# Regrouping the HGRN2 intra-chunk decay levels into three runs and issuing the sample-state updates together

A Trainium2 kernel in Tile, reviewed for correctness before it was run.

## The reference

~~~python
import math
import jax, jax.numpy as jnp
from jax import lax
import numpy as np
D_MODEL = 1024
BATCH = 1
SEQ = 512
DEPTH = 1
DEC_BATCH = 8
DEC_SEQ = 4
PAST_LEN = 4096
PAGE_SIZE = 128
HG_HEADS = 4
HG_DK = 128
HG_DV = 128
HG_CHUNK = 64
MLA_HEADS = 4
QK_NOPE = 128
QK_ROPE = 64
V_DIM = 128
Q_LORA = 768
KV_LORA = 256
ROPE_THETA = 10000.0
Q_BLOCK = 128
D_FF = 2816
EPS = 1e-6
HG_KW = HG_HEADS * HG_DK
HG_WIDTH = HG_HEADS * HG_DV
MLA_WIDTH = MLA_HEADS * V_DIM
MIX_WIDTH = HG_WIDTH + MLA_WIDTH
IN_SIZES = (HG_KW, HG_KW, HG_WIDTH, HG_WIDTH, Q_LORA, KV_LORA, QK_ROPE)
IN_WIDTH = sum(IN_SIZES)
IN_OFFSETS = [int(v) for v in np.cumsum(IN_SIZES)[:-1]]
N_NORMS = 6
kernel_name = "hymba_hgrn2_mla_macaron_step"
def rmsnorm(x, g):
    xf = x.astype(jnp.float32)
    y = xf * lax.rsqrt(jnp.mean(xf * xf, axis=-1, keepdims=True) + EPS)
    return (y * g.astype(jnp.float32)).astype(x.dtype)
def rope(x, pos):
    half = x.shape[-1] // 2
    inv = ROPE_THETA ** (-jnp.arange(half, dtype=jnp.float32) / half)
    ang = pos.astype(jnp.float32)[:, None] * inv[None, :]
    cos = jnp.cos(ang)[:, None, :]
    sin = jnp.sin(ang)[:, None, :]
    xf = x.astype(jnp.float32)
    x1, x2 = xf[..., :half], xf[..., half:]
    out = jnp.concatenate([x1 * cos - x2 * sin, x1 * sin + x2 * cos], axis=-1)
    return out.astype(x.dtype)
def swiglu(x, wg, wu, wd):
    return (jax.nn.silu(x @ wg) * (x @ wu)) @ wd
def hgrn2_chunked(q, k, v, logf, s0):
    B, L, H, DK = q.shape
    DV = v.shape[-1]
    C = math.gcd(L, HG_CHUNK)
    n = L // C
    def chunks(a):
        return a.astype(jnp.float32).reshape(B, n, C, H, a.shape[-1]).transpose(1, 0, 3, 2, 4)
    tril = jnp.tril(jnp.ones((C, C), dtype=bool))
    def step(S, inp):
        qc, kc, vc, gc = inp
        b = jnp.cumsum(gc, axis=-2)
        diff = b[..., :, None, :] - b[..., None, :, :]
        decay = jnp.exp(jnp.where(tril[:, :, None], diff, -jnp.inf))
        A = jnp.einsum('bhtsk,bhsk->bhts', decay * qc[..., :, None, :], kc)
        o = jnp.einsum('bhts,bhsv->bhtv', A, vc) + jnp.einsum('bhtk,bhkv->bhtv', qc * jnp.exp(b), S)
        bl = b[..., -1:, :]
        S_new = jnp.exp(bl[..., 0, :])[..., None] * S + jnp.einsum('bhsk,bhsv->bhkv', kc * jnp.exp(bl - b), vc)
        return S_new, o
    S_fin, o = lax.scan(step, s0.astype(jnp.float32), (chunks(q), chunks(k), chunks(v), chunks(logf)))
    o = o.transpose(1, 0, 3, 2, 4).reshape(B, L, H, DV)
    return o.astype(v.dtype), S_fin.astype(s0.dtype)
def mla_attend(q_lat, q_rope, c_kv, k_rope, q_pos, k_pos):
    B, T = q_lat.shape[:2]
    blk = math.gcd(T, Q_BLOCK)
    nb = T // blk
    scale = 1.0 / math.sqrt(QK_NOPE + QK_ROPE)
    def blocks(a):
        return jnp.moveaxis(a.reshape(B, nb, blk, *a.shape[2:]), 1, 0)
    def one(args):
        ql, qr, qp = args
        s = (jnp.einsum('bqhr,bsr->bhqs', ql, c_kv) + jnp.einsum('bqhd,bsd->bhqs', qr, k_rope)).astype(jnp.float32) * scale
        s = jnp.where(k_pos[None, None, None, :] <= qp[None, None, :, None], s, -jnp.inf)
        p = jax.nn.softmax(s, axis=-1).astype(c_kv.dtype)
        return jnp.einsum('bhqs,bsr->bqhr', p, c_kv)
    out = lax.map(one, (blocks(q_lat), blocks(q_rope), q_pos.reshape(nb, blk)))
    return jnp.moveaxis(out, 0, 1).reshape(q_lat.shape)
def mixer(u, pos, past_ckv, past_kr, past_pos, s0, lb, w_in, q_norm_g, w_q_up, kv_norm_g, w_kv_up, hg_norm_g, w_out):
    B, T, _ = u.shape
    z = u @ w_in
    hq, hf, hi, hg, cq, ckv, kr = jnp.split(z, IN_OFFSETS, axis=-1)
    f = lb + (1.0 - lb) * jax.nn.sigmoid(hf.astype(jnp.float32))
    logf = jnp.log(f)
    k = 1.0 - f
    q = jax.nn.silu(hq)
    heads = lambda a, d: a.reshape(B, T, HG_HEADS, d)
    o_h, s_fin = hgrn2_chunked(heads(q, HG_DK), heads(k, HG_DK), heads(hi, HG_DV), heads(logf, HG_DK), s0)
    o_h = rmsnorm(o_h, hg_norm_g) * jax.nn.silu(heads(hg, HG_DV))
    cq = rmsnorm(cq, q_norm_g)
    qh = jnp.einsum('btc,chd->bthd', cq, w_q_up)
    q_nope = qh[..., :QK_NOPE]
    q_r = rope(qh[..., QK_NOPE:], pos)
    c_kv = rmsnorm(ckv, kv_norm_g)
    k_r = rope(kr[:, :, None, :], pos)[:, :, 0, :]
    w_uk = w_kv_up[..., :QK_NOPE]
    w_uv = w_kv_up[..., QK_NOPE:]
    q_lat = jnp.einsum('bthd,rhd->bthr', q_nope, w_uk)
    keys_c = jnp.concatenate([past_ckv, c_kv], axis=1)
    keys_r = jnp.concatenate([past_kr, k_r], axis=1)
    k_pos = jnp.concatenate([past_pos, pos])
    o_lat = mla_attend(q_lat, q_r, keys_c, keys_r, pos, k_pos)
    o_m = jnp.einsum('bthr,rhv->bthv', o_lat, w_uv)
    o = jnp.concatenate([o_h.reshape(B, T, HG_WIDTH), o_m.reshape(B, T, MLA_WIDTH)], axis=-1)
    return o @ w_out, c_kv, k_r, s_fin
def layer(h, pos, past_ckv, past_kr, past_pos, s0, lb, norm_g, wg, wu, wd,
          w_in, q_norm_g, w_q_up, kv_norm_g, w_kv_up, hg_norm_g, w_out):
    h = h + 0.5 * rmsnorm(swiglu(rmsnorm(h, norm_g[0]), wg[0], wu[0], wd[0]), norm_g[1])
    m, c_kv, k_r, s_fin = mixer(rmsnorm(h, norm_g[2]), pos, past_ckv, past_kr, past_pos, s0, lb,
                                w_in, q_norm_g, w_q_up, kv_norm_g, w_kv_up, hg_norm_g, w_out)
    h = h + rmsnorm(m, norm_g[3])
    h = h + 0.5 * rmsnorm(swiglu(rmsnorm(h, norm_g[4]), wg[1], wu[1], wd[1]), norm_g[5])
    return h, c_kv, k_r, s_fin
def setup_inputs(seed: int = 0) -> dict:
    key = jax.random.key(seed)
    ks = jax.random.split(key, 20)
    n_pages = PAST_LEN // PAGE_SIZE
    n_used = DEC_BATCH * n_pages
    n_pool = (5 * n_used) // 4
    nrm = lambda k, shape, s: jax.random.normal(k, shape, dtype=jnp.float32) * s
    page_table = jax.random.permutation(ks[5], n_pool)[:n_used].reshape(DEC_BATCH, n_pages).astype(jnp.int32)
    return {
        "x_prompt": nrm(ks[0], (BATCH, SEQ, D_MODEL), 1.0),
        "x_sample": nrm(ks[1], (DEC_BATCH, DEC_SEQ, D_MODEL), 1.0),
        "cache_kv_latent": nrm(ks[2], (DEPTH, n_pool, PAGE_SIZE, KV_LORA), 1.0),
        "cache_k_rope": nrm(ks[3], (DEPTH, n_pool, PAGE_SIZE, QK_ROPE), 1.0),
        "state_hgrn": nrm(ks[4], (DEPTH, DEC_BATCH, HG_HEADS, HG_DK, HG_DV), 0.5),
        "page_table": page_table,
        "hgrn_lb_logits": nrm(ks[6], (DEPTH + 1, HG_KW), 0.5),
        "norm_g": 1.0 + nrm(ks[7], (DEPTH, N_NORMS, D_MODEL), 0.1),
        "w_ffn_gate": nrm(ks[8], (DEPTH, 2, D_MODEL, D_FF), D_MODEL ** -0.5),
        "w_ffn_up": nrm(ks[9], (DEPTH, 2, D_MODEL, D_FF), D_MODEL ** -0.5),
        "w_ffn_down": nrm(ks[10], (DEPTH, 2, D_FF, D_MODEL), D_FF ** -0.5),
        "w_in": nrm(ks[11], (DEPTH, D_MODEL, IN_WIDTH), D_MODEL ** -0.5),
        "q_norm_g": 1.0 + nrm(ks[12], (DEPTH, Q_LORA), 0.1),
        "w_q_up": nrm(ks[13], (DEPTH, Q_LORA, MLA_HEADS, QK_NOPE + QK_ROPE), Q_LORA ** -0.5),
        "kv_norm_g": 1.0 + nrm(ks[14], (DEPTH, KV_LORA), 0.1),
        "w_kv_up": nrm(ks[15], (DEPTH, KV_LORA, MLA_HEADS, QK_NOPE + V_DIM), KV_LORA ** -0.5),
        "hg_norm_g": 1.0 + nrm(ks[16], (DEPTH, HG_DV), 0.1),
        "w_out": nrm(ks[17], (DEPTH, MIX_WIDTH, D_MODEL), MIX_WIDTH ** -0.5),
    }
def reference(x_prompt, x_sample, cache_kv_latent, cache_k_rope, state_hgrn, page_table,
              hgrn_lb_logits, norm_g, w_ffn_gate, w_ffn_up, w_ffn_down, w_in, q_norm_g, w_q_up,
              kv_norm_g, w_kv_up, hg_norm_g, w_out):
    Bp, Tp, _ = x_prompt.shape
    Bs, Ts, _ = x_sample.shape
    past_len = page_table.shape[1] * cache_kv_latent.shape[2]
    pos_p = jnp.arange(Tp, dtype=jnp.int32)
    pos_s = past_len + jnp.arange(Ts, dtype=jnp.int32)
    past_pos_s = jnp.arange(past_len, dtype=jnp.int32)
    empty_pos = jnp.zeros((0,), dtype=jnp.int32)
    lb_all = jnp.cumsum(jax.nn.softmax(hgrn_lb_logits.astype(jnp.float32), axis=0), axis=0)
    hp, hs = x_prompt, x_sample
    ckv_p, kr_p, st_p, ckv_s, kr_s, st_s = [], [], [], [], [], []
    for l in range(DEPTH):
        w = (lb_all[l], norm_g[l], w_ffn_gate[l], w_ffn_up[l], w_ffn_down[l], w_in[l], q_norm_g[l],
             w_q_up[l], kv_norm_g[l], w_kv_up[l], hg_norm_g[l], w_out[l])
        hp, c1, r1, s1 = layer(hp, pos_p,
                               jnp.zeros((Bp, 0, KV_LORA), hp.dtype), jnp.zeros((Bp, 0, QK_ROPE), hp.dtype),
                               empty_pos, jnp.zeros((Bp, HG_HEADS, HG_DK, HG_DV), hp.dtype), *w)
        past_c = cache_kv_latent[l][page_table].reshape(Bs, past_len, KV_LORA)
        past_r = cache_k_rope[l][page_table].reshape(Bs, past_len, QK_ROPE)
        hs, c2, r2, s2 = layer(hs, pos_s, past_c, past_r, past_pos_s, state_hgrn[l], *w)
        ckv_p.append(c1); kr_p.append(r1); st_p.append(s1)
        ckv_s.append(c2); kr_s.append(r2); st_s.append(s2)
    return (hp, hs, jnp.stack(ckv_p), jnp.stack(kr_p), jnp.stack(st_p),
            jnp.stack(ckv_s), jnp.stack(kr_s), jnp.stack(st_s))
_drawn_inputs = setup_inputs
def setup_inputs(seed=0):
    import zlib
    import numpy as np
    out = dict(_drawn_inputs(seed))
    spreads = {}
    factors = {'cache_k_rope': 3.51, 'q_norm_g': 3.498}
    for name, (base, spread) in spreads.items():
        noise = np.random.default_rng([zlib.crc32(name.encode()), seed]).standard_normal(out[name].shape)
        drawn = base * np.exp(spread * noise) if base else spread * noise
        out[name] = __import__('jax').numpy.asarray(drawn.astype(out[name].dtype))
    for name, factor in factors.items():
        out[name] = (out[name] * factor).astype(out[name].dtype)
    return out
~~~

## The kernel before

This version passed the check below.

Parts that the change does not touch are left out, as marked.

~~~python
import numpy as np
from contextlib import nullcontext, ExitStack, contextmanager
import concourse.bass as bass
import concourse.tile as tile
from concourse import mybir
from concourse._compat import with_exitstack
F32 = mybir.dt.float32
F32R = mybir.dt.float32r
BF16 = mybir.dt.bfloat16
I32 = mybir.dt.int32
U8 = mybir.dt.uint8
AF = mybir.ActivationFunctionType
ALU = mybir.AluOpType
AX = mybir.AxisListType
P = 128
D = 1024
KD = D // P
TP = 512
NB = 8
NT = 4
TS = NB * NT
T = TP + TS
HS = (256, T - 256)
HM = max(HS)
W2 = T // 2
WARM = 2
PACE = 0.75
DFF = 2816
NF = DFF // P
FCH = (((0, 6), (6, 6), (12, 6), (18, 4)), ((0, 6), (6, 6), (12, 5), (17, 5)))
NH = 4
R = 256
RD = 64
QL = 768
KQ = QL // P
PAST = 4096
PAGE = 128
NPG = PAST // PAGE
ROWS = 8
NBLK = PAST * NB // (P * ROWS)
EPS = 1e-6
SCALE = 1.0 / float(np.sqrt(192.0))
NEG = -1e30
STAG = 5
PJ = (0, 0, 0, 0, 4, 4, 2, 1)
DP = 6
LAG, BEG = 2, 0
PJ0, LOOK = 4, 1
W1 = (5, 7)
NPS, PRT = {"ps": 2, "po": 1, "pm": 1, "acc": 4}, "ps"
CYC = ("ps", "po", "ps", "pm")
W0 = 0
JOBS = (0, 1, 2, 6, 7, 8, 3, 4, 5)
CQ, NST = (0, 0, 0, 3, 1), 3
FILL = (13, (7, 8, 9), (1, 2, 3, 4), 4)
PTB, PEB, QNB = 2, 3, 1
LEP, LXP, EB, XB = (), (), 2, 2
PAT = (2, 2, 2, 2, 2, 2, 2, 3, 4, 2, 2, 3, 2)
PATL = (2, 1, 2, 1, 2, 1, 2, 2, 3, 1, 1, 2, 1)
NW, WX = 2, 2
NDEC = 100
JS = ((8, 9), (0, 1), (2, 3), (4, 5), (6, 7))
KHB = 3
LEVELS = (32, 16, 8, 4, 2, 1)
CH = 64
C_ID, C_COS, C_SIN, C_RST, C_CAUS, C_NEW, C_VB, C_P8, C_S4, C_SL = np.cumsum([0, 128, T, T, T, 128, TS, 2, 1, 32]).tolist()
C_SH = C_SL + 16
C_W = C_SH + 2 * TS
V_QG, V_KVG, V_HGG, V_LB = 48, 54, 56, 57
V_N = 65
def _constants():
    cf = np.zeros((P, C_W), np.float32)
    p = np.arange(P)
    cf[:, C_ID : C_ID + P] = np.eye(P, dtype=np.float32)
    pos = np.concatenate([np.arange(TP), PAST + np.tile(np.arange(NT), NB)]).astype(np.float32)
    half = RD // 2
    inv = np.power(np.float32(10000.0), -np.arange(half, dtype=np.float32) / np.float32(half)).astype(np.float32)
    ang = pos[None, :] * inv[p % half][:, None]
    cf[:, C_COS : C_COS + T] = np.cos(ang)
    cf[:, C_SIN : C_SIN + T] = np.sin(ang) * np.where(p % RD < half, -1.0, 1.0)[:, None]
    t = np.arange(T)
    cf[:, C_RST : C_RST + T] = np.where(t < TP, t % CH != 0, t % NT != 0)[None, :]
    cf[:, C_CAUS : C_CAUS + P] = np.where(p[None, :] <= p[:, None], 0.0, NEG)
    qb, qt = p // (NT * NH), (p // NH) % NT
    s = np.arange(TS)
    ok = (s[None, :] // NT == qb[:, None]) & (s[None, :] % NT <= qt[:, None])
    cf[:, C_NEW : C_NEW + TS] = np.where(ok, 0.0, NEG)
    cf[:, C_VB : C_VB + 2] = p[:, None] % TS // NT == 2 * (p[:, None] // TS) + np.arange(2)[None, :]
    for r in range(2):
        cf[:, C_SH + r * TS : C_SH + (r + 1) * TS] = (p[:, None] % TS == s[None, :]) & (s[None, :] // NT == 4 * r + p[:, None] // TS)
    cf[:, C_P8] = p % 16
    cf[:, C_S4 : C_S4 + 32] = p[:, None] % 32 == np.arange(32)[None, :]
    cf[:, C_SL : C_SL + 16] = p[:, None] % 16 == np.arange(16)[None, :]
    cm = np.zeros((P, len(LEVELS) + 1, CH), np.float32)
    pc, tc_ = p % CH, np.arange(CH)
    for i, m in enumerate(LEVELS):
        cm[:, i] = (pc[:, None] // (2 * m) == tc_[None, :] // (2 * m)) & (pc[:, None] // m % 2 == 0) & (tc_[None, :] // m % 2 == 1)
    cm[:, len(LEVELS)] = pc[:, None] == tc_[None, :]
    return cf, cm
@with_exitstack
# ... lines 101 to 105 left out
):
    nc = tc.nc
    sb = ctx.enter_context(tc.tile_pool(name="sb", bufs=1))
    act = ctx.enter_context(tc.tile_pool(name="act", bufs=1))
    pp = ctx.enter_context(tc.tile_pool(name="pp", bufs=1, space=bass.MemoryType.PSUM))
    dr = ctx.enter_context(tc.tile_pool(name="dr", bufs=1, space=bass.MemoryType.DRAM))
    cur = [sb]
    nc.scalar.preload_act_table_set("natural_log_exp_and_others")
    halves = (slice(0, HS[0]), slice(HS[0], T))
    even = (slice(0, W2), slice(W2, T))
    BOTH = (0, 1)
    def mk(shape, dt, tag, bufs=1, pool=None):
        return (pool or cur[-1]).tile(shape, dt, name=tag, tag=tag, bufs=bufs)
    @contextmanager
    def scope(name):
        with tc.tile_pool(name=name, bufs=1, reuse_waits="tile") as p_:
            cur.append(p_)
            yield p_
            cur.pop()
    turns = [0]
    def ps(name, tag="ps", own=False):
# ... lines 127 to 129 left out
        return pp.tile([P, 512], F32, name=name, tag=tag, bufs=NPS[tag])
    def f32(ap):
        return ap.bitcast(F32)
    def actslot(name, x, dt=F32, shape=None, n=None):
        return mk(shape or [P, KD, n or HS[x]], dt, name + "ab"[x], pool=act)
    ident = mk([P, P], F32, "ident")
    h = [None, None]
    def hslices(lo, n, parts=halves):
        out = []
        for x in BOTH:
            o = parts[x].start
            a, b = max(lo, o), min(lo + n, parts[x].stop)
            if a < b:
                out.append((x, slice(a - o, b - o), slice(a - lo, b - lo)))
        return out
    def gcol(j):
        return gv[:, j : j + 1]
    def split(hi, lo, src, eng=None):
        nc.scalar.copy(hi, src)
        (eng or nc.vector).tensor_tensor(lo, src, f32(hi), op=ALU.subtract)
    def tmp(tag, n, bufs=2, pool=sb):
        return mk([P, HM], F32, tag, bufs, pool=pool)[:, :n]
    def sumsq(srcs, eng=None):
        n = srcs[0].shape[-1]
        acc = tmp("ssq", n)
        for k, s in enumerate(srcs):
            if k == 0:
                nc.scalar.activation(acc, s, AF.Square)
            else:
                q = tmp("sq1", n)
                nc.scalar.activation(q, s, AF.Square)
                (eng or nc.vector).tensor_tensor(acc, acc, q, op=ALU.add)
        return allsum(acc)
    def allsum(acc):
# ... lines 164 to 167 left out
    def rstd(out, ss, n, r=None):
        t = tmp("rs_t", out.shape[-1])
        if r is None:
            nc.scalar.activation(t, ss, AF.Ln, scale=1.0 / n, bias=epst)
            return nc.scalar.activation(out, t, AF.Exp, scale=-0.5)
        else:
            nc.vector.tensor_tensor(t, r, r, op=ALU.mult)
            nc.vector.scalar_tensor_tensor(t, ss, 1.0 / n, t, op0=ALU.mult, op1=ALU.mult)
            nc.scalar.activation(t, t, AF.Ln, scale=1.0, bias=epst)
            nc.scalar.activation(t, t, AF.Exp, scale=-0.5)
            nc.vector.tensor_tensor(out, t, r, op=ALU.mult)
    def scaled_split(hi, lo, src, g):
        nc.scalar.mul(hi, src, g)
        nc.vector.scalar_tensor_tensor(lo, src, g, f32(hi), op0=ALU.mult, op1=ALU.subtract)
    def parted_u(norm, x):
        n = h[x].shape[-1]
        u = actslot("uh", x, F32R, n=n), actslot("ul", x, F32R, n=n), tmp("rn" + "ab"[x], n, 1)
        def part(ks):
            for k in ks:
                scaled_split(u[0][:, k], u[1][:, k], h[x][:, k], gcol(norm * 8 + k))
        return u, part
# ... lines 189 to 197 left out
    def weight(srcs, kt, staged=False, home=None):
# ... lines 199 to 209 left out
        else:
            wh, wl = home
        n = P // len(srcs)
        for i, s in enumerate(srcs):
            nc.sync.dma_start(w[:, :kt, i * n : (i + 1) * n], s)
        with tc.issue_after(behind[1].ins) if behind[1] is not None else nullcontext():
            nc.scalar.copy(wh[:, :kt], w[:, :kt])
        nc.vector.tensor_tensor(wl[:, :kt], w[:, :kt], f32(wh[:, :kt]), op=ALU.subtract)
        return wh, wl, kt
    def mm3(out, pairs):
        n = 0
        last = 3 * len(pairs) - 1
        for (ah, al), (bh, bl) in pairs:
            for a, b in ((ah, bh), (ah, bl), (al, bh)):
# ... lines 224 to 231 left out
    def gemm_q(wt, act_, step=2):
# ... lines 233 to 235 left out
        for k in range(kt):
            if k and k % step == 0:
                yield
            for i, (a, b) in enumerate(((wh, act_[0]), (wh, act_[1]), (wl, act_[0]))):
                nc.tensor.matmul(acc[:, :n], a[:, k], b[:, k], start=k + i == 0, stop=k == kt - 1 and i == 2)
        return acc[:, :n]
    def gemm_2(wts, act_):
        kt = wts[0][2]
        n = act_[0].shape[-1]
        accs = [ps("acc", "acc")[:, :n] for _ in wts]
        for ks in (range(kt - 1), (kt - 1,)):
            for (wh, wl, _), acc in zip(wts, accs):
                for k in ks:
                    for i, (a, b) in enumerate(((wh, act_[0]), (wh, act_[1]), (wl, act_[0]))):
                        nc.tensor.matmul(acc, a[:, k], b[:, k], start=k + i == 0, stop=k == kt - 1 and i == 2)
            if len(ks) > 1:
# ... lines 252 to 369 left out
    sp = sst.enter_context(tc.tile_pool(name="str", bufs=1, side="right", reuse_waits="tile"))
    UB = [[actslot(n, x, F32R, n=W2) for n in ("uh", "ul")] for x in BOTH]
# ... lines 372 to 376 left out
    def raw_pair(src, f):
        return [raw(src, f + i) for i in range(2)]
    def parts(pair, ks):
        return [t[:, ks] for t in pair]
    lo4, hi4 = slice(0, 4), slice(4, 8)
# ... lines 382 to 394 left out
    def ucol(x, k):
        return [t[:, k % 4] for t in ((B11, B21), (U4, B22))[x][k // 4]]
    def classic(ws, C, x, col=ucol, r=None):
        for i in range(2):
            acc = ps("acc", "acc")[:, :W2]
# ... lines 400 to 485 left out
    U = [None, None]
    hsp = dr.tile([P, KD, T], F32, name="hsp", tag="hsp")
# ... lines 488 to 491 left out
    with scope("ffn0") as pool:
# ... lines 493 to 522 left out
        def seven(w, C, mid=None):
            w1, w2 = w
            S = mk([P, 2, 4, P], F32, "S", 2)
# ... lines 526 to 539 left out
            X, Y, Z = ps("X", "acc")[:, :W2], ps("Y", "acc")[:, :W2], ps("Z")[:, :W2]
# ... lines 541 to 585 left out
        for j in range(NF // 2):
            if j:
                late = G, V
            G, V = (c[:, j % 2] for c in Cq)
# ... lines 590 to 600 left out
            if j:
                H = [mk([P, 2, 2, W2], F32R, n, 3) for n in ("hh", "hl")]
# ... lines 603 to 616 left out
        H = [mk([P, 2, 2, W2], F32R, n, 3) for n in ("hh", "hl")]
        for i in range(2):
            gated(H, G, V, i)
        hs.append(H)
        f0, nf = NF - 6, 6
        if True:
            if True:
                sst.close()
                st = stg.enter_context(tc.tile_pool(name="st", bufs=1, side="right", reuse_waits="tile"))
                h = [actslot("h", x, n=W2) for x in BOTH]
                sacc = {x: tmp("ssm" + "ab"[x], W2, 1, pool) for x in BOTH}
            for grp in ((0, 1), (2,), tuple(range(KD - STAG, KD))):
# ... lines 629 to 632 left out
                accs = {}
                def lastdown(x, d, ks):
                    if (x, d) not in accs:
                        accs[x, d] = ps("acc", "acc")[:, :W2]
                    for k in ks:
                        for n, (p, q) in enumerate(((0, 0), (0, 1), (1, 0))):
                            nc.tensor.matmul(accs[x, d], wts[d][p][:, k], hs[k // 2][q][:, k % 2, x], start=k + n == 0, stop=k == nf - 1 and n == 2)
                late = grp[0] == 0
# ... lines 641 to 644 left out
                for x in BOTH:
                    for d in grp:
                        lastdown(x, d, range(4 if late else 0, nf))
                        acc = accs[x, d]
                        nc.vector.tensor_tensor(mT[x][:, d], mT[x][:, d], acc, op=ALU.add)
                        scale_sq(sacc[x], mT[x], d, gq, 1)
                    if staged:
                        ends.append(post(x, mT[x], sacc[x], None, to_mix))
                        next(ends[-1])
        wcnt[0] += 1
        first_w = []
        for n, i in enumerate(JOBS[:NST]):
            first_w.append(weight([wcols(w_in, 0, KD, 2048 + i * P)], KD, True))
            if n == 0:
                nc.sync.dma_start(h[1], x_t[1])
# ... lines 660 to 662 left out
        for x in BOTH:
            nc.sync.dma_start(hsp[:, :, even[x]], h[x])
    oT = [actslot("m", x) for x in BOTH]
    u4 = {}
    def fetch(x, slot, src):
        h[x] = mk([P, KD, HS[x]], F32, slot, pool=dK if slot == "q0" else act)
        nc.sync.dma_start(h[x], src)
    dK = ctx.enter_context(tc.tile_pool(name="dk", bufs=1))
# ... lines 671 to 674 left out
    def project(x, nxt=None):
# ... lines 676 to 678 left out
        for k in range(KD):
            split(oh[:, k], ol[:, k], oT[x][:, k])
        yield
        mT = actslot("m", x)
# ... lines 683 to 689 left out
    with scope("mix") as mx_:
# ... lines 691 to 699 left out
        def cq(j, a, x):
# ... lines 701 to 703 left out
            if j:
                nc.vector.tensor_tensor(s_q[x], s_q[x], q, op=ALU.add)
        def kvz(j, a, x):
            nc.scalar.copy(zkv[:, j, even[x]], a)
# ... lines 708 to 715 left out
        def some(n):
            for i in [i for _, i in zip(range(n), jobs)]:
                srcs, ev, j = job(i)
                w = weight(srcs, KD)
# ... lines 720 to 730 left out
        for k in range(KD):
            for z, (w, _, _) in zip(zx, first):
                for n, (a, b) in enumerate(((0, 0), (0, 1), (1, 0))):
                    nc.tensor.matmul(z, w[a][:, k], U[1][b][:, k], start=k + n == 0, stop=k == KD - 1 and n == 2)
        for z, (w, ev, j) in zip(zx, first):
            ev(j, z, 1)
        for x in BOTH:
            rstd_u(U[x], x)
        stg.close()
        def rope(dst, src):
# ... lines 741 to 745 left out
            nc.vector.tensor_tensor(dst, src, cosT, op=ALU.mult)
            nc.vector.tensor_tensor(dst, dst, sw, op=ALU.add)
        def hgrn(hd):
            def zcol(z, off):
                w = weight([wcols(w_in, 0, KD, off + hd * P)], KD)
                for x, hs in enumerate(even):
                    a = yield from gemm_q(w, U[x])
                    nc.vector.tensor_tensor(z[:, hs], a, U[x][2], op=ALU.mult)
                    if x == 0:
                        yield
            H = {}
            def four(out, t):
                for g in range(0, P, TS):
                    nc.tensor.matmul(out[g : g + TS, :P], t[:, TP:], ident, start=True, stop=True, skip_group_check=True)
            def pre():
                q = mk([P, T], F32, "g_q", 2)
# ... lines 762 to 770 left out
                sigmoid(f, k)
                nc.vector.tensor_scalar(out=f, in0=f, scalar1=lb1[:, hd : hd + 1], scalar2=lb[:, hd : hd + 1], op0=ALU.mult, op1=ALU.add)
                nc.vector.tensor_scalar(out=k, in0=f, scalar1=-1.0, scalar2=1.0, op0=ALU.mult, op1=ALU.add)
                nc.scalar.activation(f, f, AF.Ln)
                nc.vector.tensor_tensor_scan(b, rst, f, 0.0, op0=ALU.mult, op1=ALU.add)
                yield
                v = mk([P, T], F32, "g_f", 2)
                yield from zcol(v, 1024)
                vn = mk([P, 4, P], F32, "g_vn", 2)
                tp = ps("tp")
                for c in range(4):
                    nc.tensor.transpose(tp[:, c * P : (c + 1) * P], v[:, c * P : (c + 1) * P], ident)
                nc.scalar.copy(vn, tp.rearrange("p (c d) -> p c d", c=4))
                tp = ps("tp")
                four(tp, v)
                vs = mk([P, P], F32, "g_vs", 2)
                nc.scalar.copy(vs, tp[:, :P])
                yield
                gt = gx[:, 2 * (hd % 2) + 1]
                yield from zcol(gt, 1536)
                sg = mk([P, T], F32, "g_sg")
                sigmoid(sg, gt)
                nc.vector.tensor_tensor(gt, gt, sg, op=ALU.mult)
                H.update(q=q, k=k, b=b, vn=vn, vs=vs, gt=gt)
                yield
            def chunks():
                for c in range(4):
                    for e in range(2):
                        yield c, e, slice(e * CH, (e + 1) * CH), slice((2 * c + e) * CH, (2 * c + e + 1) * CH)
            def levels():
                q, k, b = H["q"], H["k"], H["b"]
                A = mk([P, 4, CH], F32, "g_A")
                As = mk([TS, TS], F32, "g_As")
                nc.gpsimd.memset(A, 0.0)
                nc.gpsimd.memset(As, 0.0)
                for l, m in enumerate(LEVELS + (0,)):
                    if m:
                        n = (T if m <= 2 else TP) // (2 * m)
                        E = mk([P, T], F32, "g_E", EB)
                        X = mk([P, T], F32, "g_X", XB)
                        def v4(t):
                            return t[:, : n * 2 * m].rearrange("p (n t m) -> p n t m", t=2, m=m)
                        c_ = v4(b)[:, :, 0, m - 1 : m].broadcast_to([P, n, m])
                        eng = nc.gpsimd if m in LEP else nc.vector
                        eng.tensor_tensor(v4(E)[:, :, 0], c_, v4(b)[:, :, 0], op=ALU.subtract)
                        eng.tensor_tensor(v4(E)[:, :, 1], v4(b)[:, :, 1], c_, op=ALU.subtract)
                        nc.scalar.activation(E[:, : n * 2 * m], E[:, : n * 2 * m], AF.Exp)
                        eng = nc.gpsimd if m in LXP else nc.vector
                        eng.tensor_tensor(v4(X)[:, :, 0], v4(k)[:, :, 0], v4(E)[:, :, 0], op=ALU.mult)
                        eng.tensor_tensor(v4(X)[:, :, 1], v4(q)[:, :, 1], v4(E)[:, :, 1], op=ALU.mult)
                        kx, qx = X, X
                    else:
                        kx, qx = k, q
                    pa = ps("pa")
                    if m:
                        w = CH // (2 * m)
                        def up(t):
                            return t.rearrange("p (n t m) -> p n t m", t=2, m=m)[:, :, 1]
                        for c, e, es, cs in chunks():
                            nc.tensor.matmul(pa[es, c * 32 : (c + 1) * 32].rearrange("p (n m) -> p n m", m=m), kx[:, cs], up(qx[:, cs]), start=True, stop=True, skip_group_check=True)
                        Av = A.rearrange("p c (n t m) -> p c n t m", t=2, m=m)[:, :, :, 1]
                        mv = up(msk[:, l])[:, None].broadcast_to([P, 4, w, m])
                        pv = pa[:, :P].rearrange("p (c n m) -> p c n m", c=4, m=m)
                        nc.vector.copy_predicated(Av, mv, pv)
                    else:
                        for c, e, es, cs in chunks():
                            nc.tensor.matmul(pa[es, c * CH : (c + 1) * CH], kx[:, cs], qx[:, cs], start=True, stop=True, skip_group_check=True)
                        nc.vector.copy_predicated(A, msk[:, l : l + 1, :].broadcast_to([P, 4, CH]), pa[:, : 4 * CH].rearrange("p (c t) -> p c t", c=4))
                    if m <= 2:
                        pa = ps("pa")
                        nc.tensor.matmul(pa[:TS, :TS], kx[:, TP:], qx[:, TP:], start=True, stop=True)
                        nc.vector.copy_predicated(As, msk[:TS, l, :TS], pa[:TS, :TS])
                    yield
                H.update(A=A, As=As)
            def rows(o, out, n, m):
                ss = mk([P, 4], F32, "g_ss", 2)[:m, :n]
                sq = mk([P, P], F32, "g_sq", 2)
                for c in range(n):
                    nc.scalar.activation(sq[:m], o[:m, c * P : (c + 1) * P], AF.Square, accum_out=ss[:, c : c + 1])
                nc.scalar.activation(ss, ss, AF.Ln, scale=1.0 / P, bias=epst[:m])
                nc.scalar.activation(ss, ss, AF.Exp, scale=-0.5)
                nc.vector.tensor_tensor(out, o[:m, : n * P].rearrange("p (c v) -> p c v", c=n), ss[:, :, None].broadcast_to([m, n, P]), op=ALU.mult)
            def tail():
                q, k, b, vn, vs, gt, A, As = (H[n] for n in ("q", "k", "b", "vn", "vs", "gt", "A", "As"))
                eb = mk([P, T], F32, "g_eb")
                nc.scalar.activation(eb, b, AF.Exp)
                nc.vector.tensor_tensor(q, q, eb, op=ALU.mult)
                kd = mk([P, T], F32, "g_E", EB)
                for lo, n, m in ((0, TP // CH, CH), (TP, NB, NT)):
                    bv = b[:, lo : lo + n * m].rearrange("p (n m) -> p n m", m=m)
                    nc.vector.tensor_tensor(kd[:, lo : lo + n * m].rearrange("p (n m) -> p n m", m=m), bv[:, :, m - 1 : m].broadcast_to([P, n, m]), bv, op=ALU.subtract)
                nc.scalar.activation(kd, kd, AF.Exp)
                nc.vector.tensor_tensor(k, k, kd, op=ALU.mult)
                kn = mk([P, 4, P], F32, "g_kn")
                tp = ps("tp")
                for c in range(4):
                    nc.tensor.transpose(tp[:, c * P : (c + 1) * P], k[:, c * P : (c + 1) * P], ident)
                nc.scalar.copy(kn, tp.rearrange("p (c d) -> p c d", c=4))
                tp = ps("tp")
                four(tp, k)
                ks = mk([P, P], F32, "g_ks")
                nc.scalar.copy(ks, tp[:, :P])
                yield
                S0 = mk([P, NB, P], F32, "g_S0")
                nc.sync.dma_start(S0, state[:, hd].rearrange("b k v -> k b v"))
                pS = [ps("pS") for _ in range(2)]
                for c, e, es, cs in chunks():
                    nc.tensor.matmul(pS[e][:, c * P : (c + 1) * P], kn[es, c], vn[es, c], start=True, stop=True, skip_group_check=True)
                Sc = mk([P, 8, P], F32, "g_S")
                nc.vector.tensor_copy(Sc[:, 0], pS[0][:, :P])
                for c, e, es, cs in chunks():
                    i = 2 * c + e
                    if i:
                        nc.vector.scalar_tensor_tensor(Sc[:, i], Sc[:, i - 1], eb[:, cs.stop - 1 : cs.stop], pS[e][:, c * P : (c + 1) * P], op0=ALU.mult, op1=ALU.add)
                o = ps("o")
                for c, e, es, cs in chunks():
                    nc.tensor.matmul(o[es, c * P : (c + 1) * P], A[es, c], vn[es, c], start=c == 0, stop=c == 0, skip_group_check=True)
                nc.sync.dma_start(st_p[hd], Sc[:, 7])
                yield
                for c, e, es, cs in chunks():
                    if c + e:
                        nc.tensor.matmul(o[es, c * P : (c + 1) * P], q[:, cs], Sc[:, 2 * c + e - 1], start=False, stop=True, skip_group_check=True)
                ob = mk([P, 4, P], F32, "g_o")
                rows(o, ob, 4, P)
                oq = ps("oq")
                for r in range(2):
                    for c in range(4):
                        nc.tensor.matmul(oq[c * TS : (c + 1) * TS, r * P : (r + 1) * P], q[:, TP:], S0[:, 4 * r + c], start=True, stop=True, skip_group_check=True)
                oqs = mk([P, 2, P], F32, "g_oq")
                nc.scalar.copy(oqs, oq[:, : 2 * P].rearrange("p (r v) -> p r v", r=2))
                nc.vector.tensor_tensor(S0, S0, eb[:, TP:].rearrange("p (b t) -> p b t", t=NT)[:, :, NT - 1 : NT].broadcast_to([P, NB, P]), op=ALU.mult)
                vb = mk([P, 2, P], F32, "g_vb")
                nc.vector.tensor_tensor(vb, vs[:, None, :].broadcast_to([P, 2, P]), vblk[:, :, None].broadcast_to([P, 2, P]), op=ALU.mult)
                yield
                o = ps("o")
                nc.tensor.matmul(o[:TS, :P], As, vs[:TS], start=True, stop=False, skip_group_check=True)
                for r in range(2):
                    nc.tensor.matmul(o[:TS, :P], sel_s[:, r], oqs[:, r], start=False, stop=r == 1, skip_group_check=True)
                osb = mk([TS, 1, P], F32, "g_os")
                rows(o, osb, 1, TS)
                yield
                tp = ps("tp")
                for c in range(4):
                    nc.tensor.transpose(tp[:, c * P : (c + 1) * P], ob[:, c], ident)
                for x, ts, hs in ((0, slice(0, 2 * P), slice(0, 2 * P)), (1, slice(2 * P, TP), slice(0, 2 * P))):
                    nc.vector.scalar_tensor_tensor(oT[x][:, hd, hs], tp[:, ts], hgc, gt[:, ts], op0=ALU.mult, op1=ALU.mult)
                for r in range(2):
                    pS = [ps("pS") for _ in range(2)]
                    for g in (2 * r, 2 * r + 1):
                        gs = slice(g * TS, (g + 1) * TS)
                        nc.tensor.matmul(pS[g % 2][:, : 2 * P], ks[gs], vb[gs].rearrange("p b d -> p (b d)"), start=True, stop=True)
                    for g in (2 * r, 2 * r + 1):
                        nc.vector.tensor_tensor(S0[:, 2 * g : 2 * g + 2], S0[:, 2 * g : 2 * g + 2], pS[g % 2][:, : 2 * P].rearrange("p (b d) -> p b d", b=2), op=ALU.add)
                    if r == 0:
                        tp = ps("tp")
                        nc.tensor.transpose(tp[:, :TS], osb[:, 0], ident[:TS, :TS])
                        nc.vector.scalar_tensor_tensor(oT[1][:, hd, 2 * P :], tp[:, :TS], hgc, gt[:, TP:], op0=ALU.mult, op1=ALU.mult)
                    yield
                nc.sync.dma_start(st_s[:, hd].rearrange("b k v -> k b v"), S0)
            return pre, levels, tail
        with scope("hg"):
            rst = mk([P, T], F32, "rst")
            nc.scalar.dma_start(rst, cf[:, C_RST : C_RST + T])
            vblk = mk([P, 2], F32, "vblk")
            nc.scalar.dma_start(vblk, cf[:, C_VB : C_VB + 2])
            sel_s = mk([P, 2, TS], F32, "sel_s")
            nc.scalar.dma_start(sel_s, cf[:, C_SH : C_SH + 2 * TS].rearrange("p (r t) -> p r t", r=2))
            hgc = gcol(V_HGG)
            gx = mk([P, 4, T], F32, "ha", pool=act)
            hs_ = [hgrn(hd) for hd in range(NH)]
            for _ in hs_[0][0]():
                pass
            for hd in range(NH):
                nx = hs_[hd + 1][0]() if hd + 1 < NH else some(CQ[hd])
                step = 0
                for ph in hs_[hd][1:]:
                    for _ in ph():
                        for _ in range((PAT if hd + 1 < NH else PATL)[step]):
                            next(nx, None)
                        step += 1
                for _ in nx:
                    pass
        with scope("at2"):
            Vh = mk([P, 4, NH * P], F32R, "Vh")
            Vl = mk([P, 4, NH * P], F32R, "Vl")
            ukT = mk([P, NH, R], F32, "ukT")
            qrh = mk([P, 2, T], F32R, "qrh")
            qrl = mk([P, 2, T], F32R, "qrl")
            Q = [(qh[x], ql[x]) for x in BOTH]
            with scope("kv"):
                wkv = mk([P, 2, 1024], F32, "wkv")
# ... lines 962 to 964 left out
                krT = mk([P, T], F32, "krT")
                for x, hs in enumerate(even):
                    nc.vector.tensor_tensor(krz[:, hs], krz[:, hs], U[x][2], op=ALU.mult)
                for x, hs in enumerate(even):
                    rstd(s_kv[:, hs], sumsq([zc[:, j, hs] for j in range(2)]), R, U[x][2])
                rope(krT, krz)
# ... lines 971 to 981 left out
                for g in range(2):
                    pu = ps("pu")
                    for i in range(2):
                        for j in range(2):
                            nc.tensor.transpose(pu[:, (2 * i + j) * P : (2 * i + j + 1) * P], wk4[:, j, 2 * g + i, :P], ident)
                    nc.scalar.copy(ukT[:, 2 * g : 2 * g + 2], pu.rearrange("p (h r) -> p h r", h=2))
                more(9)
                uv = actslot("ul", 0, F32R, [P, 2, 2, NH * P])
                for j in range(2):
                    split(uv[:, 0, j].rearrange("p (h c) -> p h c", h=NH), uv[:, 1, j].rearrange("p (h c) -> p h c", h=NH), wk4[:, j, :, P:])
                Knh, Knl = (actslot(n, 1, F32R, [P, NH, TP]) for n in ("uh", "ul"))
                def keys(hd):
                    a = ps("acc", "acc")
                    mm3(a, [((uk[:, 0, j, hd], uk[:, 1, j, hd]), (Kh[:, j, :TP], Kl[:, j, :TP])) for j in range(2)])
                    split(Knh[:, hd], Knl[:, hd], a)
                def values(i):
                    a = ps("acc", "acc")
                    ts = slice(i * P, (i + 1) * P)
                    mm3(a, [((Kh[:, j, ts], Kl[:, j, ts]), (uv[:, 0, j], uv[:, 1, j])) for j in range(2)])
                    split(Vh[:, i], Vl[:, i], a)
                for x in BOTH:
                    rstd(s_q[x], allsum(s_q[x]), QL, U[x][2])
                for g in range(2):
                    w = weight([w_qr[2 * g + i] for i in range(2)], KQ)
                    a = [gemm(w, Q[x]) for x in BOTH]
                    qz = mk([P, T], F32, "qz")
                    for x, hs in enumerate(even):
                        nc.vector.tensor_tensor(qz[:, hs], a[x], s_q[x], op=ALU.mult)
                    qr = mk([P, T], F32, "qr")
                    rope(qr, qz)
                    split(qrh[:, g], qrl[:, g], qr)
                    for i in range(2):
                        nc.scalar.copy(qsT[0:RD, 2, :, :, 2 * g + i], qr[i * RD : (i + 1) * RD, TP:].rearrange("p (b t) -> p b t", b=NB))
                    keys(2 * g)
                    keys(2 * g + 1)
                for i in range(4):
                    values(i)
                po = ps("po")
                for j in range(2):
                    nc.tensor.transpose(po[:TS, j * P : (j + 1) * P], ckT[:, j, TP:], ident)
                nc.vector.tensor_copy(cns, po[:TS, :R])
                nc.sync.dma_start(ckv_p, ckT[:, :, :TP])
                nc.sync.dma_start(kr_p, krT[0:RD, :TP])
                nc.sync.dma_start(ckv_s, cns)
                nc.sync.dma_start(kr_s, krT[0:RD, TP:])
                for j in range(2):
                    nc.vector.tensor_copy(kss[:, j], ckT[:, j, TP:])
                nc.vector.tensor_copy(kss[0:RD, 2], krT[0:RD, TP:])
            att = ExitStack()
            att.enter_context(scope("at3"))
# ... lines 1032 to 1050 left out
            def soft(hd, x):
# ... lines 1052 to 1057 left out
                for qt in (q0, q0 + 1):
                    qs = slice(qt * P, (qt + 1) * P)
                    ls = slice((qt - q0) * P, (qt - q0 + 1) * P)
                    N = (qt + 1) * P
                    s = ss[qt] = ps("s")
                    n = 0
                    for j in range(2):
# ... lines 1065 to 1070 left out
                        for a_, b_ in ((0, 0), (0, 1), (1, 0)):
                            nc.tensor.matmul(s[:, :N], qa[a_], ka[b_], start=n == 0, stop=False, skip_group_check=True)
                            n += 1
                    nc.tensor.matmul(s[:, qt * P : N], idb, causb, start=False, stop=True, skip_group_check=True)
                for qt in (q0, q0 + 1):
                    N = (qt + 1) * P
# ... lines 1077 to 1081 left out
                    sm = mk([P, 1], F32, "sm", 2, pool=sb)
                    nc.scalar.activation(pe[:, :N], s[:, :N], AF.Exp, scale=SCALE, bias=mx, accum_out=sm)
                    nc.vector.reciprocal(sm, sm)
                    nc.vector.tensor_scalar_mul(pe[:, :N], pe[:, :N], sm)
                return pes
            def value(hd, x, pes):
# ... lines 1088 to 1090 left out
                for qt in (q0, q0 + 1):
                    tp = ps("tp")
                    for k in range(qt + 1):
                        nc.tensor.transpose(tp[:, k * P : (k + 1) * P], pes[qt][:, k * P : (k + 1) * P], ident)
                    ds = slice((qt - q0) * P, (qt - q0 + 1) * P)
                    split(PTh[:, : qt + 1, ds], PTl[:, : qt + 1, ds], tp.rearrange("p (k t) -> p k t", k=4)[:, : qt + 1])
                o = ps("o")
                n = 0
                hs = slice(hd * P, (hd + 1) * P)
                for k in range(q0 + 2):
                    lo = P if k == q0 + 1 else 0
                    for a_, b_ in ((Vh, PTh), (Vh, PTl), (Vl, PTh)):
                        nc.tensor.matmul(o[:, lo : 2 * P], a_[:, k, hs], b_[:, k, lo:], start=n == 0, stop=n == 3 * q0 + 5, skip_group_check=True)
                        n += 1
                nc.scalar.copy(oT[x][:, NH + hd, : 2 * P], o[:, : 2 * P])
            def decode_prep():
                for j in range(10):
# ... lines 1108 to 1113 left out
            def qsplit(b):
                q = qbd[b % 2]
                bs = slice(b * 16, b * 16 + 16)
                for g in range(4):
                    gs = slice(g * 32, g * 32 + 32)
                    (nc.scalar.copy if g % 2 else nc.vector.tensor_copy)(q[gs, :, g % 2 * 16 : g % 2 * 16 + 16], qrep[gs, :, bs])
            def to_ffn(x):
# ... lines 1121 to 1152 left out
            hs2 = dr.tile([P, KD, HS[0]], F32, name="hs2", tag="hs2")
            osp = dr.tile([P, KD, HS[1]], F32, name="osp", tag="osp")
# ... lines 1155 to 1164 left out
    with scope("dec"):
# ... lines 1166 to 1285 left out
        def decode():
            H = [Half(n) for n in range(NH2)]
# ... lines 1288 to 1462 left out
_OUTS = [
# ... lines 1464 to 1503 left out
def kernel(**inputs):
# ... lines 1505 to 1509 left out
    args = [nc.dram_tensor(n, a.shape, mybir.dt.from_np(a.dtype), kind="ExternalInput").ap() for n, a in arrays.items()]
    for i, shape in enumerate(_OUTS):
        args.append(nc.dram_tensor(f"out_{i}", shape, F32, kind="ExternalOutput").ap())
# ... lines 1513 to 1517 left out
~~~

## The change

The intra-chunk attention of each HGRN2 head was built one decay level at a time, each with its own PSUM tile and a yield. The new code groups the seven levels into three runs. It prepares the scaled operands of the next run before the matmuls of the current one, and packs all chunk scores of a run side by side in one PSUM bank. Scaling now happens in place in the exponent tile, so `g_X` disappears and `g_E` gets four slots. The tail issues the four sample-state products into four banks at once, and the interleaving patterns `PAT` and `PATL` are shortened to match the fewer yields.

~~~diff
--- before.py
+++ after.py
@@ -53,11 +53,11 @@
 JOBS = (0, 1, 2, 6, 7, 8, 3, 4, 5)
 CQ, NST = (0, 0, 0, 3, 1), 3
 FILL = (13, (7, 8, 9), (1, 2, 3, 4), 4)
 PTB, PEB, QNB = 2, 3, 1
-LEP, LXP, EB, XB = (), (), 2, 2
-PAT = (2, 2, 2, 2, 2, 2, 2, 3, 4, 2, 2, 3, 2)
-PATL = (2, 1, 2, 1, 2, 1, 2, 2, 3, 1, 1, 2, 1)
+EB, RUNL = 4, ((32, 16), (8, 4), (2, 1, 0))
+PAT = (5, 5, 4, 3, 4, 2, 2, 5)
+PATL = (4, 4, 3, 2, 3, 1, 1, 3)
 NW, WX = 2, 2
 NDEC = 100
 JS = ((8, 9), (0, 1), (2, 3), (4, 5), (6, 7))
 KHB = 3
@@ -802,45 +802,54 @@
                 A = mk([P, 4, CH], F32, "g_A")
                 As = mk([TS, TS], F32, "g_As")
                 nc.gpsimd.memset(A, 0.0)
                 nc.gpsimd.memset(As, 0.0)
-                for l, m in enumerate(LEVELS + (0,)):
-                    if m:
-                        n = (T if m <= 2 else TP) // (2 * m)
-                        E = mk([P, T], F32, "g_E", EB)
-                        X = mk([P, T], F32, "g_X", XB)
-                        def v4(t):
-                            return t[:, : n * 2 * m].rearrange("p (n t m) -> p n t m", t=2, m=m)
-                        c_ = v4(b)[:, :, 0, m - 1 : m].broadcast_to([P, n, m])
-                        eng = nc.gpsimd if m in LEP else nc.vector
-                        eng.tensor_tensor(v4(E)[:, :, 0], c_, v4(b)[:, :, 0], op=ALU.subtract)
-                        eng.tensor_tensor(v4(E)[:, :, 1], v4(b)[:, :, 1], c_, op=ALU.subtract)
-                        nc.scalar.activation(E[:, : n * 2 * m], E[:, : n * 2 * m], AF.Exp)
-                        eng = nc.gpsimd if m in LXP else nc.vector
-                        eng.tensor_tensor(v4(X)[:, :, 0], v4(k)[:, :, 0], v4(E)[:, :, 0], op=ALU.mult)
-                        eng.tensor_tensor(v4(X)[:, :, 1], v4(q)[:, :, 1], v4(E)[:, :, 1], op=ALU.mult)
-                        kx, qx = X, X
-                    else:
-                        kx, qx = k, q
+                def scaled(m):
+                    n = (T if m <= 2 else TP) // (2 * m)
+                    E = mk([P, T], F32, "g_E", EB)
+                    def v4(t):
+                        return t[:, : n * 2 * m].rearrange("p (n t m) -> p n t m", t=2, m=m)
+                    c_ = v4(b)[:, :, 0, m - 1 : m].broadcast_to([P, n, m])
+                    nc.vector.tensor_tensor(v4(E)[:, :, 0], c_, v4(b)[:, :, 0], op=ALU.subtract)
+                    nc.vector.tensor_tensor(v4(E)[:, :, 1], v4(b)[:, :, 1], c_, op=ALU.subtract)
+                    nc.scalar.activation(E[:, : n * 2 * m], E[:, : n * 2 * m], AF.Exp)
+                    nc.vector.tensor_tensor(v4(E)[:, :, 0], v4(k)[:, :, 0], v4(E)[:, :, 0], op=ALU.mult)
+                    nc.vector.tensor_tensor(v4(E)[:, :, 1], v4(q)[:, :, 1], v4(E)[:, :, 1], op=ALU.mult)
+                    return E, E
+                def up(t, m):
+                    return t.rearrange("p (n t m) -> p n t m", t=2, m=m)[:, :, 1]
+                ops = [scaled(m) for m in RUNL[0]]
+                for i, ms in enumerate(RUNL):
+                    cur = ops
+                    if i + 1 < len(RUNL):
+                        ops = [scaled(m) if m else (k, q) for m in RUNL[i + 1]]
                     pa = ps("pa")
-                    if m:
-                        w = CH // (2 * m)
-                        def up(t):
-                            return t.rearrange("p (n t m) -> p n t m", t=2, m=m)[:, :, 1]
+                    col = 0
+                    outs = []
+                    for m, (kx, qx) in zip(ms, cur):
+                        w = 32 if m else CH
+                        po = pa[:, col : col + 4 * w].rearrange("p (c t) -> p c t", c=4)
+                        col += 4 * w
+                        outs.append(po)
                         for c, e, es, cs in chunks():
-                            nc.tensor.matmul(pa[es, c * 32 : (c + 1) * 32].rearrange("p (n m) -> p n m", m=m), kx[:, cs], up(qx[:, cs]), start=True, stop=True, skip_group_check=True)
-                        Av = A.rearrange("p c (n t m) -> p c n t m", t=2, m=m)[:, :, :, 1]
-                        mv = up(msk[:, l])[:, None].broadcast_to([P, 4, w, m])
-                        pv = pa[:, :P].rearrange("p (c n m) -> p c n m", c=4, m=m)
-                        nc.vector.copy_predicated(Av, mv, pv)
-                    else:
-                        for c, e, es, cs in chunks():
-                            nc.tensor.matmul(pa[es, c * CH : (c + 1) * CH], kx[:, cs], qx[:, cs], start=True, stop=True, skip_group_check=True)
-                        nc.vector.copy_predicated(A, msk[:, l : l + 1, :].broadcast_to([P, 4, CH]), pa[:, : 4 * CH].rearrange("p (c t) -> p c t", c=4))
-                    if m <= 2:
-                        pa = ps("pa")
-                        nc.tensor.matmul(pa[:TS, :TS], kx[:, TP:], qx[:, TP:], start=True, stop=True)
-                        nc.vector.copy_predicated(As, msk[:TS, l, :TS], pa[:TS, :TS])
+                            if m:
+                                nc.tensor.matmul(po[es, c].rearrange("p (n m) -> p n m", m=m), kx[:, cs], up(qx[:, cs], m), start=True, stop=True, skip_group_check=True)
+                            else:
+                                nc.tensor.matmul(po[es, c], kx[:, cs], qx[:, cs], start=True, stop=True, skip_group_check=True)
+                    if min(ms) <= 2:
+                        pb = ps("pa")
+                        for j, (kx, qx) in enumerate(cur):
+                            nc.tensor.matmul(pb[:TS, j * TS : (j + 1) * TS], kx[:, TP:], qx[:, TP:], start=True, stop=True, skip_group_check=True)
+                    for j, (m, po) in enumerate(zip(ms, outs)):
+                        l = (LEVELS + (0,)).index(m)
+                        if m:
+                            Av = A.rearrange("p c (n t m) -> p c n t m", t=2, m=m)[:, :, :, 1]
+                            mv = up(msk[:, l], m)[:, None].broadcast_to([P, 4, CH // (2 * m), m])
+                            nc.vector.copy_predicated(Av, mv, po.rearrange("p c (n m) -> p c n m", m=m))
+                        else:
+                            nc.vector.copy_predicated(A, msk[:, l : l + 1, :].broadcast_to([P, 4, CH]), po)
+                        if m <= 2:
+                            nc.vector.copy_predicated(As, msk[:TS, l, :TS], pb[:TS, j * TS : (j + 1) * TS])
                     yield
                 H.update(A=A, As=As)
             def rows(o, out, n, m):
                 ss = mk([P, 4], F32, "g_ss", 2)[:m, :n]
@@ -913,20 +922,18 @@
                 for c in range(4):
                     nc.tensor.transpose(tp[:, c * P : (c + 1) * P], ob[:, c], ident)
                 for x, ts, hs in ((0, slice(0, 2 * P), slice(0, 2 * P)), (1, slice(2 * P, TP), slice(0, 2 * P))):
                     nc.vector.scalar_tensor_tensor(oT[x][:, hd, hs], tp[:, ts], hgc, gt[:, ts], op0=ALU.mult, op1=ALU.mult)
-                for r in range(2):
-                    pS = [ps("pS") for _ in range(2)]
-                    for g in (2 * r, 2 * r + 1):
-                        gs = slice(g * TS, (g + 1) * TS)
-                        nc.tensor.matmul(pS[g % 2][:, : 2 * P], ks[gs], vb[gs].rearrange("p b d -> p (b d)"), start=True, stop=True)
-                    for g in (2 * r, 2 * r + 1):
-                        nc.vector.tensor_tensor(S0[:, 2 * g : 2 * g + 2], S0[:, 2 * g : 2 * g + 2], pS[g % 2][:, : 2 * P].rearrange("p (b d) -> p b d", b=2), op=ALU.add)
-                    if r == 0:
-                        tp = ps("tp")
-                        nc.tensor.transpose(tp[:, :TS], osb[:, 0], ident[:TS, :TS])
-                        nc.vector.scalar_tensor_tensor(oT[1][:, hd, 2 * P :], tp[:, :TS], hgc, gt[:, TP:], op0=ALU.mult, op1=ALU.mult)
-                    yield
+                tp = ps("tp")
+                nc.tensor.transpose(tp[:, :TS], osb[:, 0], ident[:TS, :TS])
+                nc.vector.scalar_tensor_tensor(oT[1][:, hd, 2 * P :], tp[:, :TS], hgc, gt[:, TP:], op0=ALU.mult, op1=ALU.mult)
+                pS = [ps("pS") for _ in range(4)]
+                for g in range(4):
+                    gs = slice(g * TS, (g + 1) * TS)
+                    nc.tensor.matmul(pS[g][:, : 2 * P], ks[gs], vb[gs].rearrange("p b d -> p (b d)"), start=True, stop=True)
+                for g in range(4):
+                    nc.vector.tensor_tensor(S0[:, 2 * g : 2 * g + 2], S0[:, 2 * g : 2 * g + 2], pS[g][:, : 2 * P].rearrange("p (b d) -> p b d", b=2), op=ALU.add)
+                yield
                 nc.sync.dma_start(st_s[:, hd].rearrange("b k v -> k b v"), S0)
             return pre, levels, tail
         with scope("hg"):
             rst = mk([P, T], F32, "rst")
~~~

## The check

The check is the build for the chip, then a run in the instruction-level simulator with its race detector on. The run must end, and the outputs must be finite and agree with the reference within bounds. The ways it can end:

A. it passes
B. a data race: two accesses to the same memory (SBUF, PSUM or DRAM) that nothing orders, a PSUM bank conflict among them
C. a semaphore race: a wait that different increments can meet, or an increment or clear that is not ordered with a wait and can change what the wait sees
D. deadlock or hang: instructions wait on each other for ever, whether the build finds the cycle, the simulator stops, or the run times out
E. NaN or inf turns up in an output or on the way
F. wrong values: finite, but they differ from the reference by more than the check allows
G. a read of memory that was never written or still holds another tile's data, or an access out of bounds
H. the build refuses the kernel: no space, an operand or instruction that the hardware rules do not allow, or a check of the builder such as low-precision accumulation
I. the chip stops the program with an error

## The review, before the run

**SBUF slots, `g_E`.** This is the riskiest reuse. Each head makes seven tiles in the order 32, 16, 8, 4, 2, 1, `kd`, with `EB` = 4.
- The first run holds two tiles, and `scaled(8)` and `scaled(4)` take the other two.
- `scaled(2)` and `scaled(1)` need the slots of 32 and 16. Their matmuls are emitted in trip `i = 0`, before trip `i = 1` calls `scaled`.
- `kd` needs the slot of 8, whose matmuls are in trip 1.
- The next head's first four tiles need the slots of 4, 2, 1 and `kd`, all of whose readers come earlier in the code.

No slot waits on a later reader. Space is unchanged: two `g_E` plus two `g_X` before, four `g_E` now, all `[P, T]`.

**In-place scaling.** `tensor_tensor(v4(E)[:, :, 0], v4(k)[:, :, 0], v4(E)[:, :, 0], ...)` reads and writes the same access pattern, so no element is overwritten before it is read. `k` and `q` change only in `tail`, after all levels.

**Unwritten columns.** For m > 2 only the first `TP` columns of `E` are written, and those matmuls read only `cs`, which lies inside `TP`. The `kx[:, TP:]` reads occur only when `min(ms) <= 2`, which is run `(2, 1, 0)`. There m = 2 and m = 1 cover all 544 columns (136·4 and 272·2), and m = 0 uses full `k` and `q`.

**PSUM width and layout.** Runs one and two use 2·128 = 256 columns. Run three uses 128 + 128 + 256 = 512, exactly one bank. `po[es, c]` is 32 or 64 columns wide, matching `up(qx[:, cs], m)` or `qx[:, cs]`. The view `"p c (n m) -> p c n m"` gives n = 32/m = `CH // (2 * m)`, the shape of `Av` and `mv`. `pb` uses columns 0–95 of its own tile.

**Written bits.** Every score matmul is a complete group with `start=True`. The Trainium skill's PSUM page says such a start clears the bank's bits over the written quadrants but not the data. Since nothing accumulates here, neighbouring columns survive. The old code already packed chunks this way.

**Bank conflicts.** All matmuls of a run precede its `copy_predicated` reads, and Tile serializes accesses of two engines to one bank of one tile. The older `rows(o, ...)` has the same pattern of column-by-column reads after many writes.

**Four `pS` tiles.** `turns` and `CYC = ("ps", "po", "ps", "pm")` point to a rotation. Any four consecutive picks are two `ps`, one `po` and one `pm`, matching `NPS`. The body of `ps` is omitted. Even with fewer slots, the add that frees `pS[0]` depends only on its own matmul and earlier work, so no cycle forms. The four K = 32 row tiles write different tiles, so they do not meet in one bank.

**Rotation and interleaving.** Levels take 4 PSUM tiles per head instead of 10. The shift of 6 swaps only the single-slot `po` and `pm`, and four heads shift by 24, which is 0 modulo 4. Yields fall from 7 + 6 to 3 + 5 = 8, the length of both patterns. Before the tail, `PAT` advances the companion 14 times and `PATL` 11 times, as before. Totals stay 30 and 21. The accumulator `o`, held across a yield, still sees 4 (or 3) companion steps.

**Python names.** `cur = ops` is local to `levels`. `mk` closes over the outer `cur` list, so pool selection is unaffected. `v4` binds its own `n` and `m` inside `scaled`. `(LEVELS + (0,)).index(m)` gives mask index 0–6. The removed `LEP`, `LXP` and `XB` have no visible remaining use.

**Tail order.** The `osb` transpose moves ahead of the state products, and `osb` was finished before the preceding yield. `S0` receives its four adds before the `st_s` store.

**Numerics.** The arithmetic per element is unchanged, and the level masks select disjoint entries.

The place of least trust is the four-bank `pS` burst, because the rotation code is not shown.

Chances: A 91%, B 2%, C 0.5%, D 2.5%, E 0.5%, F 1%, G 1%, H 1.4%, I 0.1%.

Forecast: A.

## The result

The version passed the check. It also gave the right result on a Trainium2 chip.

## Which parts matter

Each of these was run through the same check:

- the change without its part at lines 917 to 928 (from `for r in range(2):`) of the kernel before: was refused by the build ("IndexError: tuple index out of range /   line 1523, in kernel: hybrid_step_kernel(tc, *args) /   line 957, in hybrid_step_kernel: for _ in range((PAT if hd + 1 < NH else PATL)[step]):")

## Why

**Pattern length against yields.** This is the one coupling that a run decides. The loop indexes `(PAT if hd + 1 < NH else PATL)[step]` once per yield of `levels` and `tail`. The old code yields 7 + 6 = 13 times per head, which is the length of both old tuples. The new `levels` yields once per run in `RUNL`, so 3, and the new `tail` yields 5, because the two yields in `for r in range(2):` became one. The total is 8, the length of both new tuples.

With the tail part left out, the count is 3 + 6 = 9 against 8 entries. The build stops with `IndexError: tuple index out of range` at that indexing line. That run ends while the kernel is being traced, so it says nothing about the four state products themselves.

**Companion work.** Before the tail, `PAT` gives 5 + 5 + 4 = 14 steps, as seven 2s did. `PATL` gives 4 + 4 + 3 = 11, as before. Totals stay 30 and 21. The accumulator `o` is held across the second tail yield, which still carries 4 or 3 steps.

**Sample columns.** `pb` multiplies `kx[:, TP:]` for every entry of `cur`, not only those with m <= 2. This is sound because the run that triggers it is exactly `(2, 1, 0)`. There `n` is computed from `T`, and 136·4 = 272·2 = 544 columns are written, while m = 0 uses whole `k` and `q`. A run such as `(4, 2)` would read columns of `g_E` that `scaled(4)` never writes (not run).

**PSUM width.** The third run fills 128 + 128 + 256 = 512 columns, one whole bank. The 96 sample columns therefore need their own tile `pb`. A further level in that run would pass the tile's end (not run). Each score matmul has `start=True` and adds to nothing. The Trainium skill's PSUM page says such a start clears status bits, not data, so neighbouring columns keep their scores until `copy_predicated` reads them.

**`g_E` slots.** Trip 0 holds the tiles for 32 and 16 while it prepares those for 8 and 4, so four are live and `EB` is 4. The tiles for 2 and 1 reuse the slots of 32 and 16, whose matmuls were traced in trip 0. `kd` reuses the slot of 8, read in trip 1. With two slots, the first write for 8 would precede in code the matmuls that free the slot of 32. Whether the build would still find an order is not run.

**In-place scaling.** The second input and the output of each multiply are the same `v4(E)` view, so each element is read where it is written. After `pre`, `k` and `q` are overwritten only in `tail`.

**Four state products.** The four 32-row slices `ks[gs]` each write a tile of their own. The same PSUM page reports that writes from different row tiles of one tiling mode into one bank and quadrant collide. Packing two products into one 512-column tile to save slots would invite that (not run). If `ps` follows `CYC`, four consecutive picks are two `ps`, one `po` and one `pm`, exactly what `NPS` allows.

**What is not settled.** The body of `ps` and the head of `gemm_q` are not printed, so the rotation is inferred. No run isolates the four-bank burst, the in-place multiply or the value of `EB`.

## On a chip

The check looks for unordered accesses, PSUM bank conflicts among them, but in a simulator. Here the kernel was also right on a Trainium2 chip, which shows that no such collision spoiled the result of that run, and no more.

## The review in hindsight

The forecast was right. The deciding work was counting rather than trusting the shape: four `g_E` slots followed across heads, 512 columns in the third run, 544 written columns for m = 2 and m = 1, and "Yields fall from 7 + 6 to 3 + 5 = 8, the length of both patterns." The run without the tail part confirms that last count: one extra yield was enough for the build to stop.

The review treated the pattern length as a passing item under rotation and did not say what a mismatch would do. The printed indexing `[step]` shows that too many yields are a Python error at build time; too few would only leave entries unused. The claim that "Even with fewer slots" no cycle forms is plausible but no run tests it. Naming the `pS` burst as least trusted was fair, since the rotation code is left out.

## What to carry to other kernels

When a generator is merged or split, count its yields again and compare them with every table indexed per yield; here one yield too many stopped the build. When separate cases are grouped, check that what a condition on the group triggers is valid for each member, as with the columns past `TP` here. When results are packed into one PSUM tile, add up the columns against the 512 fp32 columns of a bank, check that no start flag falls in a bank and quadrant where another sum is still being accumulated, and check that matmuls from different row tiles do not write one bank and quadrant at the same time.
